# Gate phase buffer plan: a third raw weight slot, an earlier start and new staging buffers for the late modulation sums, and thinner prefetch of the conv branch activations

A Trainium2 kernel in Tile, reviewed for correctness before it was run.

## The reference

~~~python
import math
import jax, jax.numpy as jnp
from jax import lax
import numpy as np
D_MODEL = 1024
BATCH = 1
SEQ = 1024
DEPTH = 1
CHUNK = 64
Q_BLOCK = 128
SB_HEADS = 16
SB_HEAD_DIM = D_MODEL // SB_HEADS
SB_WIDTH = SB_HEADS * SB_HEAD_DIM
CONV_WIDTH = D_MODEL
CONV_K = 3
N_BRANCH = 2
FFN_HIDDEN = -(-8 * D_MODEL // (3 * 256)) * 256
IN_WIDTH = 3 * SB_WIDTH + 3 * CONV_WIDTH + N_BRANCH * D_MODEL
EPS = 1e-6
kernel_name = "stickbreak_shortconv_griffin_adaln_block"
def rmsnorm(x, g):
    xf = x.astype(jnp.float32)
    y = xf * lax.rsqrt(jnp.mean(xf * xf, axis=-1, keepdims=True) + EPS)
    return (y * g.astype(jnp.float32)).astype(x.dtype)
def stick_breaking_attention(q, k, v):
    b, s_len, h, dh = q.shape
    qh = jnp.transpose(q, (0, 2, 1, 3)).astype(jnp.float32)
    kh = jnp.transpose(k, (0, 2, 1, 3)).astype(jnp.float32)
    vh = jnp.transpose(v, (0, 2, 1, 3)).astype(jnp.float32)
    inv_sqrt = 1.0 / math.sqrt(dh)
    outs = []
    for i in range(s_len // Q_BLOCK):
        t0 = i * Q_BLOCK
        n_keys = t0 + Q_BLOCK
        qb = qh[:, :, t0:t0 + Q_BLOCK]
        kp = kh[:, :, :n_keys]
        vp = vh[:, :, :n_keys]
        z = jnp.einsum('bhqd,bhkd->bhqk', qb, kp) * inv_sqrt
        t_idx = t0 + jnp.arange(Q_BLOCK)[:, None]
        s_idx = jnp.arange(n_keys)[None, :]
        mask = s_idx < t_idx
        log_not = jnp.where(mask, jax.nn.log_sigmoid(-z), 0.0)
        excl = lax.cumsum(log_not, axis=3, reverse=True) - log_not
        log_a = jax.nn.log_sigmoid(z) + excl
        a = jnp.where(mask, jnp.exp(log_a), 0.0)
        outs.append(jnp.einsum('bhqk,bhkd->bhqd', a, vp))
    o = jnp.concatenate(outs, axis=2)
    o = jnp.transpose(o, (0, 2, 1, 3)).reshape(b, s_len, h * dh)
    return o.astype(q.dtype)
def causal_dwconv(x, w):
    ch = x.shape[-1]
    return lax.conv_general_dilated(
        x, w[:, None, :].astype(x.dtype), window_strides=(1,),
        padding=[(CONV_K - 1, 0)], dimension_numbers=('NWC', 'WIO', 'NWC'),
        feature_group_count=ch)
def setup_inputs(seed: int = 0) -> dict:
    key = jax.random.key(seed)
    ks = jax.random.split(key, 18)
    f32 = jnp.float32
    def nrm(k, shape, fan_in):
        return jax.random.normal(k, shape, f32) * (fan_in ** -0.5)
    def gain(k, shape):
        return 1.0 + 0.02 * jax.random.normal(k, shape, f32)
    return {
        "x": jax.random.normal(ks[0], (BATCH, SEQ, D_MODEL), f32),
        "c": jax.random.normal(ks[1], (BATCH, D_MODEL), f32),
        "ada_w": nrm(ks[2], (DEPTH, D_MODEL, 6 * D_MODEL), D_MODEL),
        "ada_b": 0.02 * jax.random.normal(ks[3], (DEPTH, 6 * D_MODEL), f32),
        "ln1_g": gain(ks[4], (DEPTH, D_MODEL)),
        "w_in": nrm(ks[5], (DEPTH, D_MODEL, IN_WIDTH), D_MODEL),
        "q_norm_g": gain(ks[6], (DEPTH, SB_HEAD_DIM)),
        "k_norm_g": gain(ks[7], (DEPTH, SB_HEAD_DIM)),
        "conv_w": nrm(ks[8], (DEPTH, CONV_K, CONV_WIDTH), CONV_K),
        "w_branch_a": nrm(ks[9], (DEPTH, SB_WIDTH, D_MODEL), SB_WIDTH),
        "w_branch_b": nrm(ks[10], (DEPTH, CONV_WIDTH, D_MODEL), CONV_WIDTH),
        "w_out": nrm(ks[11], (DEPTH, D_MODEL, D_MODEL), D_MODEL),
        "ln2_g": gain(ks[12], (DEPTH, D_MODEL)),
        "w_ffn_gate": nrm(ks[13], (DEPTH, D_MODEL, FFN_HIDDEN), D_MODEL),
        "w_ffn_up": nrm(ks[14], (DEPTH, D_MODEL, FFN_HIDDEN), D_MODEL),
        "w_ffn_down": nrm(ks[15], (DEPTH, FFN_HIDDEN, D_MODEL), FFN_HIDDEN),
    }
def reference(x, c, ada_w, ada_b, ln1_g, w_in, q_norm_g, k_norm_g, conv_w,
              w_branch_a, w_branch_b, w_out, ln2_g, w_ffn_gate, w_ffn_up, w_ffn_down):
    b, s_len, d = x.shape
    split_at = np.cumsum([SB_WIDTH, SB_WIDTH, SB_WIDTH,
                          CONV_WIDTH, CONV_WIDTH, CONV_WIDTH, D_MODEL])
    c_act = jax.nn.silu(c)
    for l in range(DEPTH):
        mod = c_act @ ada_w[l] + ada_b[l]
        sh1, sc1, g1, sh2, sc2, g2 = [m[:, None, :] for m in jnp.split(mod, 6, axis=-1)]
        h = rmsnorm(x, ln1_g[l]) * (1.0 + sc1) + sh1
        p = h @ w_in[l]
        q, k, v, cb, cc, cx, ga, gb = jnp.split(p, split_at, axis=-1)
        q = rmsnorm(q.reshape(b, s_len, SB_HEADS, SB_HEAD_DIM), q_norm_g[l])
        k = rmsnorm(k.reshape(b, s_len, SB_HEADS, SB_HEAD_DIM), k_norm_g[l])
        v = v.reshape(b, s_len, SB_HEADS, SB_HEAD_DIM)
        y_a = stick_breaking_attention(q, k, v)
        y_b = cb * causal_dwconv(cc * cx, conv_w[l])
        merged = (jax.nn.sigmoid(ga) * (y_a @ w_branch_a[l])
                  + jax.nn.sigmoid(gb) * (y_b @ w_branch_b[l]))
        x = x + g1 * (merged @ w_out[l])
        h = rmsnorm(x, ln2_g[l]) * (1.0 + sc2) + sh2
        f = (jax.nn.silu(h @ w_ffn_gate[l]) * (h @ w_ffn_up[l])) @ w_ffn_down[l]
        x = x + g2 * f
    return x
_drawn_inputs = setup_inputs
def setup_inputs(seed=0):
    import zlib
    import numpy as np
    out = dict(_drawn_inputs(seed))
    spreads = {}
    factors = {'ln1_g': 2.738, 'q_norm_g': 8.0, 'k_norm_g': 8.0, 'ln2_g': 5.273}
    for name, (base, spread) in spreads.items():
        noise = np.random.default_rng([zlib.crc32(name.encode()), seed]).standard_normal(out[name].shape)
        drawn = base * np.exp(spread * noise) if base else spread * noise
        out[name] = __import__('jax').numpy.asarray(drawn.astype(out[name].dtype))
    for name, factor in factors.items():
        out[name] = (out[name] * factor).astype(out[name].dtype)
    return out
~~~

## The kernel before

This version passed the check below.

Parts that the change does not touch are left out, as marked.

~~~python
import itertools
from contextlib import ExitStack
import numpy as np
import concourse.bass as bass
import concourse.tile as tile
from concourse import mybir
from concourse.masks import make_identity
F32 = mybir.dt.float32
F32R = mybir.dt.float32r
AF = mybir.ActivationFunctionType
ALU = mybir.AluOpType
AX = mybir.AxisListType
PSUM = bass.MemoryType.PSUM
DRAM = bass.MemoryType.DRAM
P = 128
T = 1024
D = 1024
KT = D // P
H = 16
DH = 64
HID = 2816
SECS = (2, 4, 3, 5)
NH = HID // P
EPS = 1e-6
PADL, PADR = 192, 224
def block_kernel(tc, x, x_t, cols, ada_1, ada_2, ada_row, w_q, w_kv, w_v1, w_cg, w_a, w_b, w_o, w_g, w_u, w_d, out):
    nc = tc.nc
    st = ExitStack()
    const = st.enter_context(tc.tile_pool(name="const", bufs=1, reuse_waits="tile"))
    bigp = st.enter_context(tc.tile_pool(name="bigp", bufs=1, reuse_waits="tile"))
    drp = st.enter_context(tc.tile_pool(name="drp", bufs=1, space=DRAM))
# ... lines 32 to 35 left out
    def big():
        return bigp.tile([P, KT, 512], F32R, tag="big", bufs=4, name=nm("big"))
    wps = [None, 0]
    def open_w(name, n):
        es = ExitStack()
        wps[:] = [es.enter_context(tc.tile_pool(name=name, bufs=1, reuse_waits="tile")), n]
        return es
    def load_w(src):
        wp, bufs = wps
        raw = gw.tile([P, 1024], F32, tag="raw", bufs=GR, name=nm("raw"))
        nc.sync.dma_start(raw, src)
        hi = wp.tile([P, 1024], F32R, tag="whi", bufs=bufs, name=nm("whi"))
        lo = wp.tile([P, 1024], F32R, tag="wlo", bufs=bufs, name=nm("wlo"))
# ... lines 49 to 51 left out
    d_q = [drp.tile([KT, P, T], F32, name=f"d_q{e}") for e in range(2)]
    d_k = [drp.tile([2, KT, P, 4, P], F32, name=f"d_k{e}") for e in range(2)]
    d_v = [drp.tile([n, P + 1, KT, P], F32, name=f"d_v{n}_{e}") for e, n in enumerate((4, 2, 2))]
    d_yb = [[drp.tile([P, KT, 512], F32, name=f"d_yb{e}{n}") for n in range(2)] for e in range(2)]
    d_ya = [drp.tile([KT, P, 2, 512], F32, name=f"d_ya{n}") for n in range(2)]
    d_sga = drp.tile([KT, P, T], F32, name="d_sga")
    d_sgb = drp.tile([KT, P, T], F32, name="d_sgb")
    d_mb = drp.tile([KT, P, T], F32, name="d_mb")
    d_g = [drp.tile([P, D], F32, name=f"d_g{e}") for e in range(2)]
    d_x1 = drp.tile([KT, P, D], F32, name="d_x1")
    d_t = {q: drp.tile([P, 2, 4, 512], F32, name=f"d_t{q}") for q in (6, 3, 5, 4)}
    d_h = [drp.tile([P, 4, 512], F32, name=f"d_h{e}") for e in range(2)]
    ident = const.tile([P, P], F32, name="dm")
    make_identity(nc, ident)
    mk = const.tile([P, D], F32, name="mk")
# ... lines 67 to 69 left out
    one = const.tile([P, 1], F32, name="one")
    nc.vector.memset(one, 1.0)
    nc.scalar.activation(one, one, AF.Sigmoid)
    sel0 = const.tile([P, 30], F32, name="sel0")
# ... lines 74 to 76 left out
    sel = const.tile([P, 30], F32R, name="sel")
    nc.scalar.activation(sel, sel0, AF.Copy)
    nhalf = const.tile([P, 8], F32, name="nhalf")
    nc.vector.memset(nhalf, -0.5)
    cst = const.tile([P, 98], F32, name="cst")
# ... lines 82 to 88 left out
    mod = const.tile([P, 4, 8], F32, name="mod")
    const.tile([P, PADL // 4], F32, name="padl")
    st.enter_context(tc.tile_pool(name="padr", bufs=1, side="right", reuse_waits="tile")).tile(
        [P, PADR // 4], F32, name="padr")
    rqs = ExitStack()
    rqp = rqs.enter_context(tc.tile_pool(name="rqp", bufs=1, side="right", reuse_waits="tile"))
    rq = rqp.tile([P, 2, 8, H], F32, name="rq")
    def rstd_of(ss, scale, pool, w, r=None, eng=nc.gpsimd):
        m = pool.tile([P, 8], F32, tag="rs_m", bufs=3, name=nm("rs_m"))
        if r is None:
            r = pool.tile([P, 8], F32, tag="rs_r", bufs=3, name=nm("rs_r"))[:, :w]
# ... lines 100 to 112 left out
    pps = psA.enter_context(tc.tile_pool(name="psA", bufs=1, space=PSUM, reuse_waits="tile"))
    def ps_pj():
        return pps.tile([P, 512], F32, tag="pj", bufs=6, name=nm("pj"))
    def ps_tr():
        return pps.tile([P, 512], F32, tag="tr", bufs=2, name=nm("tr"))
# ... lines 118 to 120 left out
    gw = gws.enter_context(tc.tile_pool(name="wpl", bufs=1, reuse_waits="tile"))
    sw = open_w("wpa", 6)
    def in_order(i0):
        prev = {}
        for i in nc.cur_bb.bb.instructions[i0:]:
            if i.engine in prev:
                tc.add_manual_dep(i, prev[i.engine].name,
# ... lines 128 to 132 left out
    xp = sx.enter_context(tc.tile_pool(name="phx", bufs=1, side="right", reuse_waits="tile"))
    sa_ = ExitStack()
    adp = sa_.enter_context(tc.tile_pool(name="adp", bufs=1, side="right", reuse_waits="tile"))
    i0 = len(nc.cur_bb.bb.instructions)
    s1 = ExitStack()
    sp = s1.enter_context(tc.tile_pool(name="start", bufs=1, reuse_waits="tile"))
    xts = xp.tile([P, KT, T], F32, name="xts")
# ... lines 140 to 142 left out
    xqs = [bigp.tile([P, 4, D], F32, tag="big", bufs=4, name=nm("xq")) for n in range(2)]
    xq = [xqs[i // 4][:, i % 4, :] for i in range(8)]
    rs = sp.tile([P, T], F32, name="rs")
    cab = sp.tile([P, D], F32, name="cab")
# ... lines 147 to 157 left out
    def load_ada(e):
        ad = adp.tile([P, 2, D], F32, tag="ada", bufs=2, name=nm("ada")) if e % 3 < 2 else sp.tile(
# ... lines 160 to 162 left out
    def load_wq(qt):
        wp, bufs = wps
        raw = gw.tile([P, 1024], F32, tag="raw", bufs=GR, name=nm("raw"))
        nc.sync.dma_start(raw, w_kv[qt // 4, qt % 4])
        hi = wp.tile([P, 1024], F32R, tag="whi", bufs=bufs, name=nm("whi"))
        lo = wp.tile([P, 1024], F32R, tag="wlo", bufs=bufs, name=nm("wlo"))
# ... lines 169 to 193 left out
    a1 = const.tile([P, 8], F32, name="a1")
    acp = sp.tile([P, 8], F32, name="acp")
    nc.vector.tensor_scalar(out=acp, in0=acol[:, 1, :], scalar1=1.0, scalar2=None, op0=ALU.add)
    def mod_sum(e):
        msum = sp.tile([P, 2], F32, tag="msum", bufs=2, name=nm("msum"))
# ... lines 199 to 204 left out
    ss1 = sp.tile([P, 8], F32, name="ss1")
# ... lines 206 to 267 left out
    NPRE = 8
# ... lines 269 to 294 left out
    ap = s2.enter_context(tc.tile_pool(name="pha", bufs=1, reuse_waits="tile"))
    s2b = ExitStack()
    mp = s2b.enter_context(tc.tile_pool(name="phm", bufs=1, side="right", reuse_waits="tile"))
    dsh = const.tile([P, 4], F32, name="dsh")
    def factors():
        tt(nc.vector, dsh, mod[:, 0, 4:8], mod[:, 0, 0:4], ALU.subtract)
        for j in range(4):
# ... lines 302 to 304 left out
            def parts(q, t):
                ts = mp.tile([P, 2, 512], F32R, tag="ts", bufs=3, name=nm("ts"))
# ... lines 307 to 309 left out
            fac_of(b[1][1], dsh[:, j:j + 1], b[0][1], ALU.subtract)
            yield
            tt(nc.vector, b[0][1], b[0][1], b[0][0], ALU.subtract)
            yield
            fac_of(b[0][0], mod[:, 0, j:j + 1], b[1][1], ALU.add)
            yield
            fac_of(b[1][0], mod[:, 0, 4 + j:5 + j], b[0][0], ALU.subtract)
            yield
            for q, t in ((6, b[1][1]), (3, b[1][0]), (4, b[0][1]), (5, b[0][0])):
                parts(q, t)
                if q in (3, 5):
                    yield
        nc.scalar.dma_start(d_h[0], hh[1][:, :4].bitcast(F32))
        nc.scalar.dma_start(d_h[1], hl[1][:, :4].bitcast(F32))
    ml = factors()
    def finish_k(ps, i, ch, q):
        sq = gw.tile([P, 512], F32, tag="wlo", bufs=GS, name=nm("qsq"))
        nc.scalar.activation(sq, ps, AF.Square)
        ss = ap.tile([P, 8], F32, tag="qss", bufs=3, name=nm("qss"))
        nc.vector.tensor_reduce(out=ss, in_=sq.rearrange("p (h d) -> p h d", d=DH), op=ALU.add, axis=AX.X)
        qn = ap.tile([P, 512], F32, tag="qn", bufs=2, name=nm("qn"))
        r = rstd_of(ss, 1.0 / DH, ap, 8)
        nc.vector.tensor_tensor(out=qn.rearrange("p (h d) -> p h d", d=DH),
                                in0=ps.rearrange("p (h d) -> p h d", d=DH),
                                in1=r.unsqueeze(2).broadcast_to([P, 8, DH]), op=ALU.mult)
        yield
        tr = ps_tr()
        for j in range(4):
            nc.tensor.transpose(tr[:, j * P:(j + 1) * P], qn[:, j * P:(j + 1) * P], ident)
        hl_ = ap.tile([P, 2, 512], F32R, tag="vs", bufs=4, name=nm("khl"))
        hi, lo = hl_[:, 0], hl_[:, 1]
        nc.scalar.activation(hi, tr, AF.Identity, scale=kgc)
        nc.vector.scalar_tensor_tensor(out=lo, in0=tr, scalar=kgc, in1=hi.bitcast(F32), op0=ALU.mult, op1=ALU.subtract)
        for e, t in ((0, hi), (1, lo)):
            q.dma_start(d_k[e][ch, i].rearrange("p j t -> p (j t)"), t.bitcast(F32))
    def finish_v(ps, i):
        vs = ap.tile([P, 512], F32, tag=("vs", "qn")[i % 2], bufs=4 - i % 2 * 2, name=nm("vs"))
# ... lines 347 to 367 left out
    def more():
        with tc.issue_after(ends[0]), tc.issue_after(ends[1]):
            next(ml, None)
    def g_raw(src):
        raw = gw.tile([P, 1024], F32, tag="raw", bufs=GR, name=nm("raw"))
        last_raw[0] = nc.sync.dma_start(raw, src)
        return raw
    last_raw = [None]
    split_at = [gw]
    def g_split(src, eng=nc.vector):
        split_at.append(split_at.pop(0))
        hi, lo = (split_at[0].tile([P, 512], F32R, tag=t_, bufs=GS if split_at[0] is gw else GS2, name=nm(t_))
                  for t_ in ("whi", "wlo"))
        nc.scalar.activation(hi, src, AF.Copy)
        tt(eng, lo, src, hi.bitcast(F32), ALU.subtract)
        return hi, lo
    gates = ([(5, j) for j in range(4)] + [(sec, j) for j in range(4) for sec in (1, 2, 0)] +
             [(sec, j) for sec in (4, 3) for j in range(4)])
    def w_of(sec, m):
        return w_q[m] if sec == 5 else w_cg[sec, m]
    def two_raw(g):
        sec, j = gates[g]
        return g_raw(w_of(sec, j)), g_raw(w_of(sec, j + 4))
    for cc in (1, 2):
        w = wq[4:] if cc == 1 else [load_w(w_kv[cc, j]) for j in range(4)]
        for i_, i in enumerate(range(8) if cc == 1 else (4, 5, 6, 7, 0, 1, 2, 3)):
# ... lines 394 to 396 left out
            if (cc, i_) == (2,3):
                raw1 = g_raw(w_of(*gates[1]))
                pre_w = [(g_split(raw1[:, :512]), g_split(raw1[:, 512:]))]
                raws = two_raw(0)
            ps = ps_pj()
            mm_tok(ps, i, w, 0, 8)
            while len(tails) >= 2:
                next(tails.pop(0), None)
            tails.append(finish_k(ps, i, cc - 1, nc.sync if (cc, i_) > (2, 5) else nc.scalar))
            next(tails[-1])
            for _ in range(2 if (cc, i_) < (1, 4) else 3):
                more()
# ... lines 409 to 414 left out
    ftp = ftx.enter_context(tc.tile_pool(name="phft", bufs=1, side="right", reuse_waits="tile"))
    ft = {q: ftp.tile([P, 2, 4, 512], F32R, name=f"ft{q}") for q in (5, 4)}
# ... lines 417 to 421 left out
    def g_prod(w, q):
        ps = g_bank()
        half_prod(ps, w, *fac[q])
        return ps
    pre_w.append((g_split(raws[0][:, :512]), g_split(raws[0][:, 512:])))
    pre = {1: tuple(g_prod(pre_w[0][q], q) for q in range(2))}
    for tl in tails:
        next(tl, None)
    pre[0] = tuple(g_prod(pre_w[1][q], q) for q in range(2))
    s2.close()
    sw.close()
    sg_ = ExitStack()
    gp = sg_.enter_context(tc.tile_pool(name="phg1", bufs=1, reuse_waits="tile"))
    split_at.append(gp)
    for t_ in ("whi", "wlo"):
        gp.tile([P, 512], F32R, tag=t_, bufs=GS2, name=nm(t_))
    ft[6] = gp.tile([P, 2, 4, 512], F32R, name="ft6")
    sg2 = ExitStack()
    gp2 = sg2.enter_context(tc.tile_pool(name="phg2", bufs=1, reuse_waits="tile"))
# ... lines 441 to 443 left out
    def g_big():
        return gp.tile([P, T + 2], F32, tag="uu", bufs=2, name=nm("uu"))
    def mods_later():
        csb, cab = g_big()[:, :D], gp.tile([P, D], F32, tag="tr", bufs=2, name=nm("cab"))
        todo, ahead = [(q, k) for q in range(len(SECS)) for k in range(KT)], []
        def load_next():
            if todo:
                tag = ("uu", "sq", "uu", "sq", "tr")[len(todo) % 5]
                ad = g_big()[:, :D] if tag == "uu" else gp.tile([P, D], F32, tag=tag, bufs=2, name=nm("ad"))
                nc.sync.dma_start(ad, ada_2[todo.pop(0)])
                ahead.append(ad)
        nc.scalar.dma_start(cab, ada_row[0:1, :].broadcast_to([P, D]))
        nc.scalar.activation(csb, cab, AF.Sigmoid)
        tt(nc.vector, cab, cab, csb, ALU.mult)
        yield
        for q, sec in enumerate(SECS):
            ms = gp.tile([P, 8], F32, tag="msum", bufs=2, name=nm("msum"))
            for k in range(KT):
                while len(ahead) < 3 and todo:
                    load_next()
                ad = ahead.pop(0)
                nc.vector.tensor_tensor_reduce(out=ad, in0=ad, in1=cab, scale=1.0, scalar=0.0, op0=ALU.mult,
                                               op1=ALU.add, accum_out=ms[:, k:k + 1])
                yield
            if sec in (3, 4):
                tt(nc.vector, mod[:, sec - 1], ms, acol[:, sec - 1], ALU.add)
                continue
            e = 0 if sec == 2 else 1
            tt(nc.vector, ms, ms, gcol[:, e], ALU.add)
            yield
            gb_ = g_big()[:, :D]
            for n in range(2):
                ps = g_ss()
                for i in range(4):
                    nc.tensor.matmul(ps[:, i * P:(i + 1) * P], ms[:, 4 * n + i:4 * n + i + 1].broadcast_to([P, P]), ident,
                                     start=True, stop=True)
                nc.scalar.activation(gb_[:, n * 512:(n + 1) * 512], ps, AF.Copy)
            nc.scalar.dma_start(d_g[e], gb_)
            yield
    def g_ss():
        return ps_tr()
    ssq = [g_ss()[:H] for n in range(2)]
    ml = mods_later()
    uu = []
    nss = [0, 0]
    ccs = {}
    def g_tile():
        return gp.tile([P, 512], F32, tag="t", bufs=2, name=nm("gt"))
    def put_q(c, m, n):
        sq2, hl_ = (gp.tile([P, 2, 512], F32R, tag=t_, bufs=2, name=nm("gt")) for t_ in ("sq", "tr"))
        hi, lo, sh, sl = hl_[:, 0], hl_[:, 1], sq2[:, 0], sq2[:, 1]
        nc.scalar.activation(hi, c, AF.Identity, scale=qgc)
        nc.vector.scalar_tensor_tensor(out=lo, in0=c, scalar=qgc, in1=hi.bitcast(F32), op0=ALU.mult, op1=ALU.subtract)
        nc.scalar.activation(c, c, AF.Square)
        nc.scalar.activation(sh, c, AF.Copy)
        tt(nc.vector, sl, c, sh.bitcast(F32), ALU.subtract)
        for e, t in ((0, hi), (1, lo)):
            nc.scalar.dma_start(d_q[e][m, :, n * 512:(n + 1) * 512], t.bitcast(F32))
        pmm.append((m, n, sh, sl))
    def sum_q(m, n, *sq):
        for t in sq:
            nc.tensor.matmul(ssq[n], sel[:, 14 - 2 * m:30 - 2 * m], t, start=(nss[n] == 0), stop=(nss[n] == 15))
            nss[n] += 1
    def end_q():
        ss = [g_tile()[:H] for n in range(2)]
        for n in range(2):
            nc.scalar.activation(ss[n], ssq[n], AF.Copy)
        yield
        tr = g_bank()
        for i in range(8):
            nc.tensor.transpose(tr[:, i * H:(i + 1) * H], ss[i // 4][:, i % 4 * P:(i % 4 + 1) * P], ident[:H, :H])
        ms = gp.tile([P, 8, H], F32, name="ms16")
        nc.vector.tensor_scalar(out=ms.rearrange("p i h -> p (i h)"), in0=tr[:, :8 * H], scalar1=1.0 / DH, scalar2=EPS,
                                op0=ALU.mult, op1=ALU.add)
        for i in range(8):
            for h in range(0, H, 8):
                yield
                nc.gpsimd.tensor_tensor(out=rq[:, 0, i, h:h + 8], in0=ms[:, i, h:h + 8], in1=nhalf, op=ALU.pow)
        nc.vector.tensor_scalar(out=rq[:, 1], in0=rq[:, 0], scalar1=-1.0, scalar2=None, op0=ALU.mult)
    def put_u(c, m, n):
        if not uu:
            uu.extend(g_big() for e in range(2))
            for e in range(2):
                nc.vector.memset(uu[e][:, :2], 0.0)
        u = uu[m // 4]
        s = n * 512
        tt(nc.vector, u[:, 2 + s:514 + s], c, ccs[m, n], ALU.mult)
        if n == 0:
            uc[m] = True
        elif not uc.get(m):
            raise ValueError(m)
        if (m, 0) not in ys and (m, 1) not in ys:
            yt = gp.tile([P, 2, 512], F32, tag="sq", bufs=2, name=nm("yt"))
            ys[m, 0], ys[m, 1] = yt[:, 0], yt[:, 1]
        y = ys[m, n]
        nc.scalar.activation(y, u[:, s + 2:s + 514], AF.Copy, scale=cw[:, m, 2:3])
        nc.vector.scalar_tensor_tensor(out=y, in0=u[:, s + 1:s + 513], scalar=cw[:, m, 1:2], in1=y, op0=ALU.mult, op1=ALU.add)
        nc.vector.scalar_tensor_tensor(out=y, in0=u[:, s:s + 512], scalar=cw[:, m, 0:1], in1=y, op0=ALU.mult, op1=ALU.add)
    def put_b(c, m, n):
        hl_ = gp.tile([P, 2, 512], F32R, tag="tr", bufs=2, name=nm("ybt"))
        tt(nc.gpsimd, c, c, ys[m, n], ALU.mult)
        nc.scalar.activation(hl_[:, 0], c, AF.Copy)
        tt(nc.vector, hl_[:, 1], c, hl_[:, 0].bitcast(F32), ALU.subtract)
        for e in range(2):
            nc.scalar.dma_start(d_yb[e][n][:, m, :], hl_[:, e].bitcast(F32))
    uc, ys = {}, {}
    pend, pmm, eq = [], [], end_q()
    with tc.high_priority(), tc.issue_after(last_raw[0].ins):
        nc.sync.dma_start(ft[6].bitcast(F32), d_t[6])
    for g, (sec, j) in enumerate(gates):
# ... lines 554 to 556 left out
        s1, s2_, s3, s4 = (gp2.tile([P, 512], F32, tag=f"ws{q}", bufs=1, name=nm("ws")) for q in range(4))
# ... lines 558 to 562 left out
        ws4 = nc.gpsimd.tensor_tensor(out=s4, in0=a12, in1=s2_, op=ALU.subtract)
        if g + 1 < len(gates):
            raws = two_raw(g + 1)
        c11, c21, c12, c22 = (gp.tile([P, 512], F32, tag=f"c{q}", bufs=2, name=nm("c")) for q in range(4))
        def put(c, m, n):
            if sec == 5:
                pend.append((c, m, n))
            elif sec > 2:
                nc.scalar.activation(c, c, AF.Sigmoid)
                nc.scalar.dma_start((d_sga, d_sgb)[sec - 3][m, :, n * 512:(n + 1) * 512], c)
            elif sec == 0:
                put_b(c, m, n)
            elif sec == 1:
                ccs[m, n] = c
            elif n == 1 and m >= 4:
                ccs["late"] = c
            else:
                put_u(c, m, n)
                if n == 0 and m >= 4:
                    put_u(ccs["late"], m, 1)
        def later(m=True):
            if m and sec in (3, 4) and g + 1 < len(gates):
                next(ml, None)
            if len(pmm) > 1 or pmm and not pend:
                sum_q(*pmm.pop(0))
            if pend:
                put_q(*pend.pop(0))
            elif g > 3 and not pmm:
                with tc.issue_after(ws4.ins):
                    next(eq, None)
        nc.scalar.activation(c11, p1, AF.Copy)
        p4 = g_prod(g_split(a22), 3) if g + 1 == len(gates) else None
        p6 = g_prod(w6, 5)
        tt(nc.vector, c21, p6, c11, ALU.add)
# ... lines 597 to 606 left out
        tt(nc.vector, c21, p7, c21, ALU.add)
        p3 = p3 or g_prod(g_split(s4), 2)
        tt(nc.vector, c12, p3, c12, ALU.add)
        put(c12, j, 1)
        later()
        p4 = p4 or g_prod(g_split(a22), 3)
        tt(nc.vector, c21, p4, c21, ALU.add)
        later()
        put(c21, j + 4, 0)
        if g + 1 == len(gates):
            for _ in eq:
                pass
        if g + 1 == len(gates):
            for _ in ml:
                pass
        elif sec in (3, 4):
            next(ml, None)
    sg2.close()
    sg_.close()
    ftx.close()
    split_at[:] = [gw]
    for e in range(2):
        nc.sync.dma_start((hh, hl)[e][1][:, :4].bitcast(F32), d_h[e])
    psA.close()
    psB = ExitStack()
    pps = psB.enter_context(tc.tile_pool(name="psB", bufs=1, space=PSUM, reuse_waits="tile"))
    fpool = ExitStack()
    fp = fpool.enter_context(tc.tile_pool(name="phf", bufs=1, reuse_waits="tile"))
    fqpool = ExitStack()
    ptp = fqpool.enter_context(tc.tile_pool(name="php", bufs=1, side="right", reuse_waits="tile"))
    s3 = ExitStack()
    bp = s3.enter_context(tc.tile_pool(name="phb", bufs=1, reuse_waits="tile"))
    NPT = 6
    pts = [ptp.tile([P, D], F32, name=f"pt{j}") for j in range(NPT)]
    FT = ((0.0, 0.0, 0.0, 2.03), (0.0, 0.0, 0.0, 1.17), (0.0, 0.0, 0.0, 0.52), (0.0, 0.0, 0.0, 0.63), (0.0, 0.0, 0.0, 1.66), (0.0, 0.0, 0.0, 0.15), (0.0, 0.0, 0.0, 0.9), (0.0, 0.0, 0.0, 1.45))
    FT0 = ((0, 1.3, 0, 0), (0, 1.3, 0, 0), (0, .65, .65, 0))
    def att_load(h):
        pr, e0 = h // 2, (h % 2) * DH
        sqt = bp.tile([P, T], F32R, tag="sq", bufs=2, name=nm("sqt"))
        skh = bp.tile([P, T], F32R, tag="skh", bufs=2, name=nm("skh"))
        skl = bp.tile([P, T], F32R, tag="skl", bufs=2, name=nm("skl"))
# ... lines 648 to 653 left out
    def load_v(h, e):
# ... lines 655 to 657 left out
        vab[t_] = bp.tile([P, KT, P], F32, tag=t_, bufs=1, name=nm(t_))
        lastld[0] = nc.sync.dma_start(vab[t_], d[e:P + e])
    def att_dv(h, part):
# ... lines 661 to 666 left out
        vt = vts[h] = bp.tile([P, KT, P], F32R, tag="vt", bufs=2, name=nm("vt"))
        nc.scalar.activation(vt[:, :, :DH], dv, AF.Copy)
        tt(nc.gpsimd if h else nc.vector, vt[:, :, DH:], dv, vt[:, :, :DH].bitcast(F32), ALU.subtract)
    def load_vlast(e):
        vl = fp.tile([P, 512], F32, tag="st", bufs=2, name=nm("vl"))[:8]
# ... lines 672 to 675 left out
    def turn_vlast(e, vl):
        tr = pps.tile([P, 512], F32, tag="tr", bufs=NTR, name=nm("tr"))
        for h in range(8):
            nc.tensor.transpose(tr[:DH, h * 8:h * 8 + 8], vl[:, h * DH:(h + 1) * DH], ident[:8, :8])
        nc.scalar.activation(vlast[:DH, 8 * e:8 * e + 8].rearrange("p h i -> p (h i)"), tr[:DH, :64], AF.Copy)
    vlast = bp.tile([P, H, 8], F32, name="vlast")
    nc.gpsimd.memset(vlast[DH:], 0.0)
# ... lines 683 to 689 left out
    def att_scores(h, i):
# ... lines 691 to 696 left out
        for s0 in range(0, n, 512):
            m = min(512, n - s0)
            z = pps.tile([P, 512], F32, tag="z", bufs=NZ, name=nm("z"))
            nc.tensor.matmul(z[:, :m], sqt[:, i * P:(i + 1) * P], skh[:, s0:s0 + m], start=True, stop=False)
            lastz[0] = nc.tensor.matmul(z[:, :m], sqt[:, i * P:(i + 1) * P], skl[:, s0:s0 + m], start=False, stop=True)
            nc.scalar.activation(pt[:, off + s0:off + s0 + m], z[:, :m], AF.Sigmoid, scale=rq[:, 1, i, h:h + 1])
            if s0 + m < n:
                yield 0
        yield 1
    def att_scan(h, i):
        pt, off = ptof[h, i], D - (i + 1) * P
        rev = slice(D - 1, off - 1 if off else None, -1)
        nc.vector.tensor_tensor_scan(out=pt[:, rev], data0=pt[:, rev], data1=mk[:, rev], initial=1.0,
                                     op0=ALU.mult, op1=ALU.max)
    def att_trans(h, i):
        pt, off = ptof.pop((h, i)), D - (i + 1) * P
        for b0 in range(0, i + 1, 4):
            nb = min(4, i + 1 - b0)
            key = (h, i // 2, b0 // 4)
            if key not in ats:
                ats[key] = (bp.tile([P, 4, 256], F32R, tag="ath", bufs=3, name=nm("ath")),
                            bp.tile([P, 4, 256], F32R, tag="atl", bufs=3, name=nm("atl")))
            th, tl = ats[key]
            tr = pps.tile([P, 512], F32, tag="tr", bufs=NTR, name=nm("tr"))
# ... lines 721 to 728 left out
    def att_av(h, g):
        pr, e0 = h // 2, (h % 2) * DH
        vt = vts[h]
        o = pps.tile([P, 256], F32, tag="o", bufs=1, name=nm("o"))
# ... lines 733 to 737 left out
        yv = bp.tile([P, 256], F32, tag="oy", bufs=4, name=nm("oy"))
# ... lines 739 to 745 left out
    NZ, NTR, NPJ, DAV, KQ = 2, 3, 2, 4, 1
    LAST = (0, 1, 2, 3, 4, 5, 6, 7)
    ORDER = (6,7,0,1,4,5,2,3)
    def attention():
        steps = [(h, i) for h in range(H) for i in (LAST if h == H - 1 else ORDER)]
        for s in range(len(steps) + DAV):
            flush[0] = s >= len(steps)
            row[0] = (FT0 + FT)[s] if s < len(FT0) else FT[s % 8] if s < len(steps) else ()
            if s < len(steps):
# ... lines 755 to 758 left out
                with tc.issue_after(lastz[0].ins) if s else ExitStack():
                    if s in (1, 2):
                        att_dv(0, s - 1)
                    if s % 8 in ((4, 6) if h % 2 else (3, 5)) and h + 1 < H:
                        att_dv(h + 1, s % 8 // 5)
                    if s % 16 in (6, 7) and s + 16 < len(steps):
                        load_v(2 * (s // 16) + 2, 7 - s % 16)
                if s == 54:
                    with tc.issue_after(lastld[0].ins):
                        vl = load_vlast(1)
                if s == 56:
                    turn_vlast(1, vl)
                yield from att_scores(h, i)
            tr_ = att_trans(*steps[s - 3]) if 0 <= s - 3 < len(steps) else iter(())
            av_ = att_av(steps[s - DAV][0], steps[s - DAV][1] // 2) if s >= DAV and s % 2 != DAV % 2 else iter(())
            yield from itertools.islice(tr_, 1)
            if s >= DAV and steps[s - DAV][1] == 5:
                yield from av_
            yield from tr_
            if s < len(steps):
                att_scan(*steps[s])
            yield from av_
    def ps_f():
        return pps.tile([P, 512], F32, tag="pj", bufs=NPJ, name=nm("pj"))
# ... lines 783 to 793 left out
    def load_yb(n):
        yh.append(big())
        yl.append(big())
        for k in range(0, KT, 2):
            for e, t in enumerate((yh, yl)):
                with tc.issue_after(lastz[0].ins):
                    nc.sync.dma_start(t[n][:, k:k + 2].bitcast(F32), d_yb[e][n][:, k:k + 2])
                yield
    def fillers():
        lds = iter(())
        for e in range(2):
            w = []
# ... lines 806 to 809 left out
            for i in range(8):
                n, t0 = i // 4, (i % 4) * P
                ps = ps_f()[:, :256]
                for k in range(KT):
                    if k in (2, 4, 6):
                        next(lds, None)
                        yield 0.65
                    wh, wl = (v[:, (k % 2) * 256:(k % 2) * 256 + 256] for v in w[k // 2])
                    sh, sl = hh[n][:, k, t0:t0 + P], hl[n][:, k, t0:t0 + P]
# ... lines 819 to 821 left out
                if i % 4 == 0:
                    v2 = fp.tile([P, 2, 512], F32, tag="yr", bufs=3, name=nm("vs1"))
# ... lines 824 to 828 left out
                if (e, i) == (1, 3):
                    lds = load_yb(0)
                yield 0.65
        def load_sb(m, n):
            sb = fp.tile([P, 512], F32, tag="sgi", bufs=2, name=nm("sgi"))
            nc.sync.dma_start(sb, d_sgb[m, :, n * 512:(n + 1) * 512])
            return sb
        wb, sbs = {}, [load_sb(m, 0) for m in range(2)]
        for _ in lds:
            pass
        lds = load_yb(1)
        for m, n in [(0, 0), (1, 0), (0, 1), (1, 1)] + [(m, n) for m in range(2, KT) for n in range(2)]:
            if n == 0:
                wb[m] = load_ch(w_b[m], nc.gpsimd)
            sb = sbs.pop(0) if sbs else load_sb(m, n)
            ps = ps_f()
            for kk in range(0, KT, KQ):
                next(lds, None)
                if kk:
                    yield 0.65 * KQ
                mm_ch(ps, wb[m], yh[n], yl[n], kk, kk + KQ)
            mb = fp.tile([P, 512], F32, tag="st", bufs=2, name=nm("mb"))
            nc.vector.tensor_tensor(out=mb, in0=ps, in1=sb, op=ALU.mult)
            nc.sync.dma_start(d_mb[m, :, n * 512:(n + 1) * 512], mb)
            yield 0.65 * KQ
    FILL = 1.5 * 16 * 5.2
    ATT = sum(sum(r) for r in FT) * H + sum(sum(a) - sum(b) for a, b in zip(FT0, FT))
    HEAD, TAIL = 32, 10.0
# ... lines 857 to 860 left out
    def fill(to):
        nonlocal tf
        while tf < to:
            d_ = next(fl, None)
            if d_ is None:
                break
            tf += d_
    with tc.high_priority():
# ... lines 869 to 873 left out
        for j in range(HEAD):
            next(fl)
    at_ = attention()
    flush, nfl, row = [0], 0, [()]
    pe, mine = len(nc.cur_bb.bb.instructions), set()
    while True:
        n0 = len(nc.cur_bb.bb.instructions)
        with tc.high_priority():
            ca_ = next(at_, -1)
        mine.update(i.name for i in nc.cur_bb.bb.instructions[n0:])
        if ca_ == -1:
            break
        ta += row[0][ca_] if ca_ is not None and row[0] else 0
        nfl += flush[0]
        with tc.issue_after(lastz[0].ins):
# ... lines 889 to 893 left out
    for i in nc.cur_bb.bb.instructions[pe:]:
        if i.engine == nc.tensor.engine or i.name in mine and i.engine in (nc.vector.engine,):
            if i.engine in prev:
                tc.add_manual_dep(i, prev[i.engine].name, mybir.DependencyInfo(mybir.DependencyClass.NoSync, mybir.DependencyReason.DATA),
# ... lines 898 to 901 left out
    wx = swx.enter_context(tc.tile_pool(name="wpx", bufs=1, side="right", reuse_waits="tile"))
    w_pre = []
    def preload_wo():
        for j in range(3):
            raw = wx.tile([P, 1024], F32, tag="raw", bufs=1, name=nm("raw"))
            nk = 1 if j == 2 else 2
            nc.sync.dma_start(raw[:, :nk * 512], w_o[0, j, :, :nk * 512])
            for k in range(nk):
                hi = wx.tile([P, 512], F32R, tag="whi", bufs=5, name=nm("whi"))
                lo = wx.tile([P, 512], F32R, tag="wlo", bufs=5, name=nm("wlo"))
                nc.scalar.activation(hi, raw[:, k * 512:(k + 1) * 512], AF.Copy)
                nc.vector.tensor_tensor(out=lo, in0=raw[:, k * 512:(k + 1) * 512], in1=hi.bitcast(F32), op=ALU.subtract)
                w_pre.append((hi, lo))
    slots = [("skl", 2), ("sq", 2), ("skh", 2), ("va", 1), ("vb", 1), ("vt", 2), ("skl", 2), ("sq", 2), ("skh", 2),
             ("ath", 3), ("atl", 3), ("ath", 3), ("atl", 3), ("ath", 3), ("atl", 3), ("vt", 2)]
    yah, yal = ([[None] * KT for n in range(2)] for e in range(2))
    with tc.high_priority():
        for n in range(2):
            for k in range(KT):
                yr2 = fp.tile([P, 2, 512], F32, tag="yr", bufs=3, name=nm("yr"))
# ... lines 922 to 925 left out
                ya2 = bp.tile([P, 2, 512], F32R, tag=tag, bufs=bufs, name=nm("ya"))
# ... lines 927 to 932 left out
    for m, n in [(0, 0), (1, 0), (0, 1), (1, 1)] + [(m, n) for m in range(2, KT) for n in range(2)]:
# ... lines 934 to 938 left out
        sa = fp.tile([P, 512], F32, tag="sgi", bufs=2, name=nm("sgi"))
        nc.sync.dma_start(sa, d_sga[m, :, n * 512:(n + 1) * 512])
        mb = fp.tile([P, 512], F32, tag="st", bufs=2, name=nm("mb"))
# ... lines 942 to 956 left out
    pps = psD.enter_context(tc.tile_pool(name="psD", bufs=1, space=PSUM, reuse_waits="tile"))
    sw = ExitStack()
    wp = sw.enter_context(tc.tile_pool(name="wpd", bufs=1, reuse_waits="tile"))
    stp = ExitStack()
    tp = stp.enter_context(tc.tile_pool(name="pht", bufs=1, reuse_waits="tile"))
    s6 = ExitStack()
    dp = s6.enter_context(tc.tile_pool(name="phd", bufs=1, reuse_waits="tile"))
    def bank():
        return pps.tile([P, 512], F32, tag="e", bufs=8, name=nm("e"))
    def load_raw(src):
        raw = wp.tile([P, 1024], F32, tag="raw", bufs=3, name=nm("raw"))
        nc.sync.dma_start(raw, src)
        return raw
    def split(src):
        hi = wp.tile([P, 512], F32R, tag="whi", bufs=8, name=nm("whi"))
        lo = wp.tile([P, 512], F32R, tag="wlo", bufs=8, name=nm("wlo"))
# ... lines 973 to 976 left out
    g1b = dp.tile([P, D], F32, name="g1b")
    nc.scalar.dma_start(g1b, d_g[0])
    a2 = const.tile([P, 8], F32, name="a2")
# ... lines 980 to 1013 left out
    NJ = NH // 2
# ... lines 1015 to 1032 left out
    def wt(q):
        return tp.tile([P, 512], F32, tag=f"wt{q}", bufs=1, name=nm("wt"))
    def wsb(q):
        return tp.tile([P, 512], F32, tag=f"ws{q}", bufs=1, name=nm("ws"))
    tails, pre = [], {}
    for ch in range(2):
# ... lines 1039 to 1046 left out
        if ch == 1:
# ... lines 1048 to 1050 left out
            r2p = sr2.enter_context(tc.tile_pool(name="phr2", bufs=1, side="right", reuse_waits="tile"))
            rh, rl = [None] * 7, [None] * 7
            rh[2], rl[2] = (r2p.tile([P, 4, 512], F32R, name=f"r{q}2") for q in "hl")
            s5 = ExitStack()
            hp = s5.enter_context(tc.tile_pool(name="phh", bufs=1, side="right", reuse_waits="tile"))
            h2t = {q: hp.tile([P, 4, 512], F32, name=f"h2b{q}") for q in ("01", "11", "00", "10")}
            h2b = [[h2t[f"{e}{n}"] for n in range(2)] for e in range(2)]
        cs = slice(ch * 512, ch * 512 + 512)
        for i in (0, 4, 1, 2, 3, 5, 6, 7) if ch else range(8):
# ... lines 1060 to 1065 left out
            xi = dp.tile([P, 512], F32, tag="xr", bufs=2, name=nm("xr"))
# ... lines 1067 to 1081 left out
            tm = dp.tile([P, 512], F32, tag="tm", bufs=1, name=nm("tm"))
# ... lines 1083 to 1087 left out
            x1 = dp.tile([P, D], F32, tag="x1", bufs=2, name=nm("x1"))
# ... lines 1089 to 1093 left out
            ss = dp.tile([P, 1], F32, tag="ss", bufs=3, name=nm("ss"))
            xn = dp.tile([P, D], F32, tag="xn", bufs=3, name=nm("xn"))
# ... lines 1096 to 1125 left out
    ep = s6.enter_context(tc.tile_pool(name="phe", bufs=1, reuse_waits="tile"))
    th, tl = big(), big()
    rh[4], rh[5], rl[4], rl[5] = th[:, 4:8], th[:, 0:4], tl[:, 4:8], tl[:, 0:4]
    for q in (6, 3):
        rh[q] = ep.tile([P, 4, 512], F32R, name=f"rh{q}")
        rl[q] = ep.tile([P, 4, 512], F32R, name=f"rl{q}")
# ... lines 1132 to 1155 left out
    cp = s7.enter_context(tc.tile_pool(name="phc2", bufs=1, side="right", reuse_waits="tile"))
    def wsum(j, e, src, eng):
        if (j, e) == (0, 1):
            s4 = cp.tile([P, 512], F32, tag="ws3", bufs=1, name=nm("ws"))
# ... lines 1160 to 1164 left out
        ws = [wsb(q) for q in range(3)] + [cp.tile([P, 512], F32, tag="ws3", bufs=1, name=nm("ws"))]
        w_sums(raw, raw2, *ws, eng)
        return (p1, p2, *ws, raw2[:, 512:])
    def ct(tag, bufs):
        return cp.tile([P, 512], F32, tag=tag, bufs=bufs, name=nm(tag))
# ... lines 1170 to 1203 left out
    d_f = {(q, j): drp.tile([P, 1024], F32, name=f"d_f{q}_{j}") for q in range(7) for j in range(NJ)}
    def put_f(q, j, src):
        fs = cp.tile([P, 2, 512], F32R, tag="fs", bufs=3, name=nm("fs"))
# ... lines 1207 to 1243 left out
    e2 = s8.enter_context(tc.tile_pool(name="phe2", bufs=1, reuse_waits="tile"))
    u2t = [e2.tile([P, 512], F32, name=f"u2t{t}") for t in range(4)]
    vt = [e2.tile([P, 512], F32, name=f"vt{t}") for t in range(4)]
    f0 = e2.tile([P, 2, 512], F32R, tag="f", bufs=6, name=nm("f"))
    wd = [bigp.tile([P, 4, 1024], F32, tag="big", bufs=4, name=nm("wd")) for n in range(4)]
    wd = [w_[:, n, :] for w_ in wd for n in range(4)] + [e2.tile([P, 1024], F32, name=nm("wdx")) for n in range(2 * NJ - 16)]
    def get_f(q, j):
        f = e2.tile([P, 2, 512], F32R, tag="f", bufs=6, name=nm("f")) if (q, j) != (0, 0) else f0
# ... lines 1252 to 1262 left out
    g2b = e2.tile([P, D], F32, name="g2b")
    p3 = [e2.tile([P, 512], F32, name=f"p3{t}") for t in range(4)]
# ... lines 1265 to 1294 left out
    def finish(o, src, add, n, t, ch):
        tt(nc.vector, o, src, add, ALU.add)
        def rest():
            cs = slice(ch * 512, ch * 512 + 512)
            i = 4 * n + t
            xo = e2.tile([P, 512], F32, tag="xo", bufs=2, name=nm("xo"))
# ... lines 1301 to 1318 left out
    def r_t2(j):
        t2 = e2.tile([P, 512], F32, tag="t2", bufs=2, name=nm("t2"))
# ... lines 1321 to 1352 left out
    for t in range(4):
        def rest(t=t):
            xo = e2.tile([P, 512], F32, tag="xo", bufs=2, name=nm("xo"))
# ... lines 1356 to 1371 left out
def kernel(x, c, ada_w, ada_b, ln1_g, w_in, q_norm_g, k_norm_g, conv_w,
# ... lines 1373 to 1385 left out
    consts = np.concatenate([
# ... lines 1387 to 1389 left out
        np.tile(np.asarray(q_norm_g)[0], 2).reshape(P, 1), np.tile(np.asarray(k_norm_g)[0], 2).reshape(P, 1),
# ... lines 1391 to 1411 left out
    for n, a in arrays.items():
        aps[n] = nc.dram_tensor(n, a.shape, mybir.dt.from_np(a.dtype), kind="ExternalInput").ap()
    aps["out"] = nc.dram_tensor("out", (T, D), F32, kind="ExternalOutput").ap()
# ... lines 1415 to 1419 left out
~~~

## The change

The change gives the gate projections a third staging slot for raw weights by rotating `g_raw` over `gw` and a one-slot tag in `gp`; dropping the `"t"` tag pays for it, and `end_q` now stages its sums in `"sq"`. The late modulation generator keeps `cab` and one reusable tile `ux` in the two `"uu"` slots. That frees both `"tr"` slots for loads and lets the generator start in the last conv gate, once the shifted products are finished. In the attention fillers the loads of the second half of `yh`/`yl` are issued on every second k step, to spread DMA traffic.

~~~diff
--- before.py
+++ after.py
@@ -367,10 +367,12 @@
     put_before(0)
     def more():
         with tc.issue_after(ends[0]), tc.issue_after(ends[1]):
             next(ml, None)
+    raw_at = [gw]
     def g_raw(src):
-        raw = gw.tile([P, 1024], F32, tag="raw", bufs=GR, name=nm("raw"))
+        raw_at.append(raw_at.pop(0))
+        raw = raw_at[0].tile([P, 1024], F32, tag="raw", bufs=GR if raw_at[0] is gw else 1, name=nm("raw"))
         last_raw[0] = nc.sync.dma_start(raw, src)
         return raw
     last_raw = [None]
     split_at = [gw]
@@ -432,8 +434,10 @@
     sw.close()
     sg_ = ExitStack()
     gp = sg_.enter_context(tc.tile_pool(name="phg1", bufs=1, reuse_waits="tile"))
     split_at.append(gp)
+    raw_at[:] = [gw, gw, gp]
+    gp.tile([P, 1024], F32, tag="raw", bufs=1, name=nm("raw"))
     for t_ in ("whi", "wlo"):
         gp.tile([P, 512], F32R, tag=t_, bufs=GS2, name=nm(t_))
     ft[6] = gp.tile([P, 2, 4, 512], F32R, name="ft6")
     sg2 = ExitStack()
@@ -443,20 +447,21 @@
     fac[3] = (hh[1][:, 0:4], hl[1][:, 0:4])
     def g_big():
         return gp.tile([P, T + 2], F32, tag="uu", bufs=2, name=nm("uu"))
     def mods_later():
-        csb, cab = g_big()[:, :D], gp.tile([P, D], F32, tag="tr", bufs=2, name=nm("cab"))
+        cab, ux = (g_big()[:, :D] for e in range(2))
         todo, ahead = [(q, k) for q in range(len(SECS)) for k in range(KT)], []
         def load_next():
             if todo:
-                tag = ("uu", "sq", "uu", "sq", "tr")[len(todo) % 5]
-                ad = g_big()[:, :D] if tag == "uu" else gp.tile([P, D], F32, tag=tag, bufs=2, name=nm("ad"))
+                tag = ("uu", "sq", "tr", "sq", "tr")[len(todo) % 5]
+                ad = ux if tag == "uu" else gp.tile([P, D], F32, tag=tag, bufs=2, name=nm("ad"))
                 nc.sync.dma_start(ad, ada_2[todo.pop(0)])
                 ahead.append(ad)
-        nc.scalar.dma_start(cab, ada_row[0:1, :].broadcast_to([P, D]))
-        nc.scalar.activation(csb, cab, AF.Sigmoid)
-        tt(nc.vector, cab, cab, csb, ALU.mult)
-        yield
+        nc.sync.dma_start(cab, ada_row[0:1, :].broadcast_to([P, D]))
+        nc.scalar.activation(ux, cab, AF.Sigmoid)
+        for n in range(2):
+            tt(nc.vector, cab[:, n * 512:n * 512 + 512], cab[:, n * 512:n * 512 + 512], ux[:, n * 512:n * 512 + 512], ALU.mult)
+            yield
         for q, sec in enumerate(SECS):
             ms = gp.tile([P, 8], F32, tag="msum", bufs=2, name=nm("msum"))
             for k in range(KT):
                 while len(ahead) < 3 and todo:
@@ -470,9 +475,9 @@
                 continue
             e = 0 if sec == 2 else 1
             tt(nc.vector, ms, ms, gcol[:, e], ALU.add)
             yield
-            gb_ = g_big()[:, :D]
+            gb_ = ux
             for n in range(2):
                 ps = g_ss()
                 for i in range(4):
                     nc.tensor.matmul(ps[:, i * P:(i + 1) * P], ms[:, 4 * n + i:4 * n + i + 1].broadcast_to([P, P]), ident,
@@ -486,10 +491,8 @@
     ml = mods_later()
     uu = []
     nss = [0, 0]
     ccs = {}
-    def g_tile():
-        return gp.tile([P, 512], F32, tag="t", bufs=2, name=nm("gt"))
     def put_q(c, m, n):
         sq2, hl_ = (gp.tile([P, 2, 512], F32R, tag=t_, bufs=2, name=nm("gt")) for t_ in ("sq", "tr"))
         hi, lo, sh, sl = hl_[:, 0], hl_[:, 1], sq2[:, 0], sq2[:, 1]
         nc.scalar.activation(hi, c, AF.Identity, scale=qgc)
@@ -504,9 +507,10 @@
         for t in sq:
             nc.tensor.matmul(ssq[n], sel[:, 14 - 2 * m:30 - 2 * m], t, start=(nss[n] == 0), stop=(nss[n] == 15))
             nss[n] += 1
     def end_q():
-        ss = [g_tile()[:H] for n in range(2)]
+        sst = gp.tile([P, 2, 512], F32, tag="sq", bufs=2, name=nm("ss"))
+        ss = [sst[:H, n] for n in range(2)]
         for n in range(2):
             nc.scalar.activation(ss[n], ssq[n], AF.Copy)
         yield
         tr = g_bank()
@@ -580,9 +584,9 @@
                 put_u(c, m, n)
                 if n == 0 and m >= 4:
                     put_u(ccs["late"], m, 1)
         def later(m=True):
-            if m and sec in (3, 4) and g + 1 < len(gates):
+            if m and (sec in (3, 4) and g + 1 < len(gates) or (sec, j) == (0, 3) and len(ys) == 16):
                 next(ml, None)
             if len(pmm) > 1 or pmm and not pend:
                 sum_q(*pmm.pop(0))
             if pend:
@@ -624,8 +628,9 @@
     sg2.close()
     sg_.close()
     ftx.close()
     split_at[:] = [gw]
+    raw_at[:] = [gw]
     for e in range(2):
         nc.sync.dma_start((hh, hl)[e][1][:, :4].bitcast(F32), d_h[e])
     psA.close()
     psB = ExitStack()
@@ -842,9 +847,10 @@
                 wb[m] = load_ch(w_b[m], nc.gpsimd)
             sb = sbs.pop(0) if sbs else load_sb(m, n)
             ps = ps_f()
             for kk in range(0, KT, KQ):
-                next(lds, None)
+                if kk % 2:
+                    next(lds, None)
                 if kk:
                     yield 0.65 * KQ
                 mm_ch(ps, wb[m], yh[n], yl[n], kk, kk + KQ)
             mb = fp.tile([P, 512], F32, tag="st", bufs=2, name=nm("mb"))
~~~

## The check

The check is the build for the chip, then a run in the instruction-level simulator with its race detector on. The run must end, and the outputs must be finite and agree with the reference within bounds. The ways it can end:

A. it passes
B. a data race: two accesses to the same memory (SBUF, PSUM or DRAM) that nothing orders, a PSUM bank conflict among them
C. a semaphore race: a wait that different increments can meet, or an increment or clear that is not ordered with a wait and can change what the wait sees
D. deadlock or hang: instructions wait on each other for ever, whether the build finds the cycle, the simulator stops, or the run times out
E. NaN or inf turns up in an output or on the way
F. wrong values: finite, but they differ from the reference by more than the check allows
G. a read of memory that was never written or still holds another tile's data, or an access out of bounds
H. the build refuses the kernel: no space, an operand or instruction that the hardware rules do not allow, or a check of the builder such as low-precision accumulation
I. the chip stops the program with an error

## The review, before the run

**Reuse of `ux` (least trusted).** One tile now serves as sigmoid output, every fifth `ada_2` landing buffer, and `gb_`. The framework orders accesses to one tile, but it cannot save a prefetched block that `gb_` overwrites before it is consumed.
- `todo` starts at 32, so load i uses `ux` when (32−i)%5 is 0: i = 2, 7, 12, 17, 22, 27.
- While `todo` lasts, `ahead` holds three entries before each pop and two after it. At the end of section 2, loads 0..9 are written and 0..7 consumed, so `ahead` holds 8 (`"tr"`) and 9 (`"sq"`). Load 7, in `ux`, was consumed at k=7, just before `gb_ = ux`.
- Load 12 is written at consumption 10. Its DMA must wait for the `d_g[0]` store, which reads the same tile.
- Section 5 writes `gb_` after all 32 loads are consumed.
- Uses of `ux` are five loads apart and the window is three, so two pending loads never share it. Load 2 comes after both halves of the `cab` product are written.

**`"uu"` slots.** There are two, held by the `uu` list of `put_u`. `(sec, j) == (0, 3)` is gate 15. The last `put_u` is in gate 14, where m=3 and m=7 finish, including the `"late"` half. `ys` then has 16 keys, and no visible line removes any. `cab` and `ux` are therefore requested after every access to the old pair, and no later `g_big` call exists.

**`"sq"` and `"tr"` at gate 15.** `ys[3]` and `ys[7]` still hold both `"sq"` slots.
- Load 1 (`"sq"`) must wait for `put_b` of (3,0) and (3,1). Those products depend on matmuls and raws already queued, not on that load. The wait is one-way.
- Load 0 (`"tr"`) waits for a `put_b` pair to be stored. The last `put_b` pair may wait for load 0's reduction, which needs only `cab`. There is no cycle.
- No visible code forces Vector program order in this phase. `in_order` is shown only near the start phase.
- In the steady state any three consecutive loads use at most two `"tr"` and two `"sq"` slots.

**`end_q` staging.** `sst` takes one `"sq"` slot once `pmm` is empty, so all `sq2` tiles have been read by `sum_q`. Only `sst[:H, n]` is written, and the transposes read exactly those 16 rows. Its release depends on the transposes alone; a `yt` tile of gate 5 may wait for it, not the reverse.

**Raw rotation.** After `raw_at[:] = [gw, gw, gp]` the calls go gw, gp, gw, gw, gp, gw. Two calls per gate put `gp` in gates 1, 3, 4, 6, 7 and so on.
- Gate 3 uses it for its first raw and gate 4 for its second, so gate 4's load waits only for gate 3's reads of `a11`/`a12`. `a22` belongs to the second raw, and that case has two gates before reuse.
- The last `gp` raw is call 44 of 46, in gate 22. `raw_at[:] = [gw]` is restored after `sg_.close()` and before the attention fillers.
- The unwritten placeholder `gp.tile(... tag="raw", bufs=1 ...)` follows the existing `whi`/`wlo` pattern.

**Space.** Removed: `"t"`, 2 × 2 KiB per partition. Added: `"raw"`, 1 × 4 KiB. The net is zero. No other visible line uses `g_tile`.

**`load_yb(1)`.** It yields eight times, one DMA each. With `KQ` = 1, `if kk % 2` gives four advances per (m, n). Items (0,0) and (1,0) give exactly eight, so every DMA is written before (0,1) reads `yh[1]`. The count is exact.

**Other checks.** `cab` moves from the scalar to the sync DMA queue with no cast; the Trainium skill's page "DMA: Bandwidth & Descriptors" treats both as hardware descriptor queues, so legality is the same. The two half-width products give the same silu values. The final gate still drains `ml`, so one extra yield loses nothing. The PSUM tags are unchanged: `g_ss` for `gb_` is used long after `ssq` is copied out.

**Residual risk.** It lies in the hidden gate lines: another `g_tile` use, or forced engine order around gate 15.

A 90%, B 1%, C 0.5%, D 3%, E 0.5%, F 2%, G 1%, H 1.5%, I 0.5%

Forecast: A

## The result

The version passed the check. It also gave the right result on a Trainium2 chip.

## Why

The passing check and the right result on a Trainium2 chip show that the whole version holds. No run with a single part removed is shown, so the reasons below come from the code.

**One tile `ux` with three jobs.** Access tracking keeps the program order of reads and writes on one tile, so the question is whether that order itself is right. While `todo` lasts, `ahead` is filled to three before each pop, so by the eighth reduction loads 0 to 9 exist and 0 to 7 are consumed. The index `len(todo) % 5` is 0 for loads 2, 7, 12, 17, 22 and 27.
- When `gb_ = ux` is filled after section 2, load 7 has been read, and loads 8 and 9 wait in `"tr"` and `"sq"`.
- Load 12 comes two reductions into the next section, after the `d_g[0]` store in program order.
- With `len(ahead) < 6`, load 7 would be written into `ux` before load 2 was reduced, and load 12 before load 7; load 12 would also still be pending there when `gb_` is filled. The values would be finite and wrong, with every access ordered (not run).

**The `"uu"` slots.** The tag has two slots, and `put_u` keeps two tiles in them. `(sec, j) == (0, 3)` is gate 15 counted from 0, and the last `put_u` calls belong to gate 14, `(2, 3)`. So `cab` and `ux` are first written after every listed use of the old pair. Had the generator started at gate 12, `(0, 2)`, the two new tiles would have stood ahead of gate 14's `put_u` reads of the old pair. Both slots would still have been needed (not run).

**`"sq"` in `end_q`.** `sst` takes a slot only once `pmm` is empty, because `later` reaches `next(eq, None)` under `elif g > 3 and not pmm`. The copies write `sst[:H, n]`, and the transposes read the same 16 rows through `ident[:H, :H]`. A read of the full 128 partitions would touch rows that no instruction wrote for this tile.

**Raw slots and space.** `raw_at` rotates through `gw`, `gp`, `gw`, and the append and pop keep the list at three entries. The 46 visible calls inside the gate loop reach `gp` last at call 44. `raw_at[:] = [gw]` follows `sg_.close()`, so later `g_raw` calls cannot name the closed pool. Space balances: two `"t"` tiles of 2 KiB per partition leave, and one `"raw"` tile of 4 KiB arrives.

**`load_yb(1)`.** It issues eight DMAs, one per advance. `if kk % 2` gives four advances per item, so (0, 0) and (1, 0) issue all eight before (0, 1) reads `yh[1]`. With `KQ` = 2 the loop would visit only even `kk`, never advance the loader, and find no `yh[1]` at (0, 1) (not run).

**What stays open.** Further `later` calls may lie in the omitted lines, so the exact trip of loads 0 and 1 cannot be counted. If load 1 falls in gate 15, its `"sq"` slot is held by `ys[3]` or `ys[7]`. A `ys` tile is released by the multiplies in `put_b`, whose inputs come from Vector adds. A Vector stream that put the reduction of load 1 ahead of those adds would close a cycle. The build and the run show that the chosen schedule has none, not how wide the margin is. Whether the change made the kernel faster is not shown.

## On a chip

The race detector in the check looks for unordered accesses, a PSUM bank conflict among them. On a chip, two engines meeting in one PSUM bank and quadrant at once raise a hardware error and can return wrong data, as the Trainium skill's page "PSUM — Partial Sum Buffer" says. Here the chip run gave the right result, so that run shows no sign of such a fault; the code and the stated result support no more.

## The review in hindsight

The forecast was right. The deciding step was listing the loads that land in `ux` and setting them against the writes of `gb_`: "At the end of section 2, loads 0..9 are written and 0..7 consumed". Placing the last `put_u` in gate 14 and counting exactly eight advances for `load_yb(1)` closed the other two places where a small error would have shown.

One step is looser than it reads. "The wait is one-way" was argued for load 1 at gate 15, but further `later` calls may lie in the omitted lines, so whether load 1 falls in that gate cannot be counted. The claim also depends on the order of the Vector stream: the adds that feed `put_b` run on that engine, as does the reduction that waits for load 1. The review did note that no visible code forces Vector program order there, and it kept 3% for a deadlock, which fits that gap.

## What to carry to other kernels

When one tile takes over several jobs, list which loads are still pending at each overwrite: dependency tracking keeps the written order but cannot tell that a prefetched value was still wanted. When a generator is started earlier, name the last user of every slot it will ask for, and check that this user does not need anything queued behind the new request on any engine. When the advance of a prefetch loop is thinned, count its steps up to the first reader.
